# A change to a kernel

A Trainium2 kernel in Tile for eight cores. Each change is traced through the code before it is run; then its result is given, and at the end why.

## The inputs

From the reference program:

~~~python
D_MODEL = 1024
BATCH = 1
SEQ = 256
DEPTH = 1
EPS = 1e-6
CONV_K = 4
SSD_D_INNER = 2 * D_MODEL
SSD_HEAD_DIM = 64
SSD_HEADS = SSD_D_INNER // SSD_HEAD_DIM
SSD_GROUPS = 4
SSD_STATE = 128
SSD_CHUNK = 128
SSD_XBC = SSD_D_INNER + 2 * SSD_GROUPS * SSD_STATE
GDN_HEADS = 8
GDN_HEAD_DIM = 128
GDN_DIM = GDN_HEADS * GDN_HEAD_DIM
GDN_CHUNK = 64
MOE_GROUPS = 4
MOE_EXPERTS_PER_GROUP = 4
MOE_EXPERTS = MOE_GROUPS * MOE_EXPERTS_PER_GROUP
MOE_TOP_K = 2
MOE_D_FF = 512
SPLIT_SIZES = (SSD_D_INNER, SSD_XBC, SSD_HEADS, 3 * GDN_DIM, GDN_HEADS, GDN_HEADS, GDN_DIM, 2 * D_MODEL)
IN_PROJ_DIM = SSD_D_INNER + SSD_XBC + SSD_HEADS + 3 * GDN_DIM + 2 * GDN_HEADS + GDN_DIM + 2 * D_MODEL
kernel_name = 'hybrid_ssd_gdn_hier_moe'
~~~

The reference program's inputs, by name, type and shape, before any split over the cores:

~~~text
x: bfloat16 [1, 256, 1024]
ln1_w: bfloat16 [1, 1024]
w_in: bfloat16 [1, 1024, 11312]
ssd_conv_w: bfloat16 [1, 4, 3072]
ssd_conv_b: bfloat16 [1, 3072]
ssd_dt_bias: bfloat16 [1, 32]
ssd_a_log: bfloat16 [1, 32]
ssd_d: bfloat16 [1, 32]
ssd_norm_w: bfloat16 [1, 2048]
w_ssd_proj: bfloat16 [1, 2048, 1024]
gdn_conv_w: bfloat16 [1, 4, 3072]
gdn_dt_bias: bfloat16 [1, 8]
gdn_a_log: bfloat16 [1, 8]
gdn_norm_w: bfloat16 [1, 128]
w_gdn_proj: bfloat16 [1, 1024, 1024]
b_merge: bfloat16 [1, 2048]
w_out: bfloat16 [1, 1024, 1024]
ln2_w: bfloat16 [1, 1024]
moe_w_group: bfloat16 [1, 1024, 4]
moe_b_group: bfloat16 [1, 4]
moe_w_expert: bfloat16 [1, 1024, 16]
moe_b_expert: bfloat16 [1, 16]
moe_w_gate: bfloat16 [1, 16, 1024, 512]
moe_w_up: bfloat16 [1, 16, 1024, 512]
moe_w_down: bfloat16 [1, 16, 512, 1024]
final_norm_w: bfloat16 [1024]
~~~

## The kernel

This version passes the check below. Parts that the changes do not touch are left out, as marked.

~~~python
from collections import deque
from contextlib import ExitStack
import concourse.bass as bass
import concourse.tile as tile
from concourse import mybir
from concourse.kernels.custom_comms.mesh import (
    tile_mesh_allgather_device,
    tile_mesh_alltoall_device,
)
F32 = mybir.dt.float32
BF = mybir.dt.bfloat16
H = mybir.dt.float16
AF = mybir.ActivationFunctionType
ALU = mybir.AluOpType
AX = mybir.AxisListType
ALLC = ("core_a", "core_b", "hbm")
GROUPS = [list(range(8))]
O_Z, O_XBC = 0, 2048
O_B, O_C = O_XBC + 2048, O_XBC + 2048 + 512
O_DT = 5120
O_Q = 5152
O_A = O_Q + 3072
O_ZG = O_A + 16
O_G = O_ZG + 1024
def input_shard_spec():
    return {
        "ssd_dt_bias": (None, ALLC),
        "ssd_a_log": (None, ALLC),
# ... lines 29 to 41 left out
def kernel(tc, ins, outs):
    nc = tc.nc
    out = outs[0]
    V, S, G, T = nc.vector, nc.scalar, nc.gpsimd, nc.tensor
    x = ins["x"]
    win = ins["w_in"]
    with ExitStack() as ctx:
# ... lines 49 to 52 left out
        pp = ctx.enter_context(tc.psum_pool(name="pp", bufs=4))
        def ps(shape, dtype=F32, tag="ps"):
            return pp.tile(shape, dtype, tag=tag, name=tag)
        def pf(shape, dtype=F32):
            return ps(shape, dtype, "pf")
        def st(shape, dtype, name, keep=False):
            return (sb if keep else cur[0]).tile(shape, dtype, name=name)
        def mm(o, l, r, start=True, stop=True):
            return T.matmul(o, lhsT=l, rhs=r, start=start, stop=stop)
        def tt(eng, o, a, b, op):
            return eng.tensor_tensor(out=o, in0=a, in1=b, op=op)
        def ts(eng, o, a, s1, op0, s2=None, op1=None):
            if op1 is None:
                eng.tensor_scalar(out=o, in0=a, scalar1=s1, scalar2=None, op0=op0)
            else:
                eng.tensor_scalar(out=o, in0=a, scalar1=s1, scalar2=s2, op0=op0, op1=op1)
        def stt(o, a, s, b, op0, op1, **kw):
            return V.scalar_tensor_tensor(out=o, in0=a, scalar=s, in1=b, op0=op0, op1=op1, **kw)
        def act(o, i, f, **kw):
            S.activation(out=o, in_=i, func=f, **kw)
# ... lines 73 to 88 left out
        evS = st([128, 8, 42], F32, "evS", keep=True)
        ones = st([128, 128], F32, "ones", keep=True)
        V.memset(ones[:], 1.0)
        warmt = st([128, 256], H, "warmt", keep=True)
        V.memset(warmt[:], 0.0)
# ... lines 94 to 103 left out
        def warm(n, t=None):
            p = pf([128, 256])
            t = warmt if t is None else t
            for _ in range(n):
                mm(p[:], t[:, 0:128], t[:, 0:256])
        def sel(name, pattern, cm, base, op, src=None, keep=False, w=128, dtype=F32):
            t = st([128, w], dtype, name, keep=keep)
            s_ = ones[:, 0:w] if src is None else src[:]
            o_ = t[:]
            if len(pattern) > 1:
                s_ = s_.rearrange("p (a b) -> p a b", b=pattern[1][1])
                o_ = o_.rearrange("p (a b) -> p a b", b=pattern[1][1])
            G.affine_select(out=o_, in_=s_, pattern=pattern, compare_op=op, fill=0.0, base=base, channel_multiplier=cm)
            return t
        pid = nc.partition_id()
        vpid = nc.vector.partition_id()
        early = st([128, 1], F32, "early")
        V.tensor_copy(early[:], ones[:, bass.ds(vpid, 1)])
        grp = pid // 2
        def wload(off, n, name, mult):
            t = st([128, 8, n], BF, name)
            nc.sync.dma_start(out=t[:], in_=win[0, :, bass.ds(off + mult, n)].rearrange("(k p) c -> p k c", p=128))
            return t
        ET = mybir.EngineType
        ctx.enter_context(tc.manual_schedule(engines={ET.SP}))
        D = nc.sync.dma_start
        D(out=x_sb[0][:], in_=x[0, 0:128, :])
# ... lines 131 to 173 left out
        def wload_moe(t, name, e, pat):
            D(out=t[:], in_=ins[name][0, e].rearrange(pat, p=128))
# ... lines 176 to 180 left out
        with tc.manual_schedule(engines={ET.Pool}):
            idb = sel("idb", [[1, 128]], -1, 0, ALU.is_equal, keep=True, dtype=BF)
            ident = sel("ident", [[1, 128]], -1, 0, ALU.is_equal, keep=True)
            idh = sel("idh", [[1, 128]], -1, 0, ALU.is_equal, keep=True, dtype=H)
            U = sel("U", [[1, 128]], -1, 0, ALU.is_ge, dtype=H)
            SG = sel("SG", [[-1, 128]], 1, 0, ALU.is_gt, dtype=H)
            bd0 = sel("bd0", [[-16, 8], [0, 16]], 1, 0, ALU.is_ge, src=SG, dtype=H)
            mA = sel("mA", [[16, 8], [0, 16]], -1, 15, ALU.is_ge, src=bd0, dtype=H)
            SU = sel("SU", [[1, 128]], -1, -1, ALU.is_ge, keep=True, dtype=H)
            mN = st([128, 128], H, "mN")
# ... lines 191 to 203 left out
        def proj(w, c0, alloc):
            p = alloc([128, 256])
            for k in range(8):
                mm(p[:], w[:, k, c0:c0 + 128], uT[:, k, :], k == 0, k == 7)
            return p
        ctx.enter_context(tc.manual_schedule(engines={ET.PE, ET.DVE, ET.Activation}))
        pool_order = ExitStack()
        pool_order.enter_context(tc.manual_schedule(engines={ET.Pool}))
        warm(18)
        lps = pf([128, 8], BF)
# ... lines 214 to 216 left out
        act(alrow[:], brow[:, 8:13], AF.Exp)
        S.copy(ln1T[:], lps[:])
        dgx = st([128, 2, 128], F32, "dgx")
        for k in range(8):
            p = (ps if k % 2 else pf)([128, 256], BF)
            for i in range(2):
                T.transpose(p[:, i * 128:(i + 1) * 128], x_sb[i][:, k * 128:(k + 1) * 128], idb[:])
            if k % 2 == 0:
                ts(V, uT[:, k, :], p[:], ln1T[:, k:k + 1], ALU.mult)
            else:
                act(uT[:, k, :], p[:], AF.Copy, scale=ln1T[:, k:k + 1])
        for i in range(2):
# ... lines 229 to 231 left out
        def halves(dst, src, n):
            p = pf([128, n], BF)
            T.transpose(p[:], src[:], idb[:n, :n])
            ts(V, dst[:], p[:], 0.5, ALU.mult)
        aps = pf([128, 2, 5])
        mm(aps[:, 0, :], ones[0:1, :], alrow[:])
        mm(aps[:, 1, :], onesh[0:1, :], brow[:, 0:5])
        class Part:
            def __init__(self, w, c0, alloc):
                self.w, self.c0, self.p, self.k = w, c0, alloc([128, 256]), 0
            def go(self, n):
                for k in range(self.k, self.k + n):
                    mm(self.p[:], self.w[:, k, self.c0:self.c0 + 128], uT[:, k, :], k == 0, k == 7)
                self.k += n
                return self.p
        pk_ = Part(wk, 0, ps)
        pk_.go(6)
        halves(vTA, vecA, 12)
        p = ps([128, 256])
        mm(p[:], ones[:], dgx[:].rearrange("p i t -> p (i t)"))
        rB = st([128, 256], F32, "rB")
        S.copy(rB[:], p[:])
        pk = pk_.go(2)
        bias5 = st([128, 5], F32, "bias5")
        S.copy(bias5[:], aps[:, 1, :])
        alb = st([128, 5], F32, "alb")
        S.copy(alb[:], aps[:, 0, :])
        def diags(vT, r0, name, eng):
            d = st([128, 4, 128], H, name)
            tt(eng, d[:], idh[:].unsqueeze(1).to_broadcast([128, 4, 128]),
               vT[:, r0:r0 + 4].unsqueeze(2).to_broadcast([128, 4, 128]), ALU.mult)
            return d
        def evict(p, name, dtype=H):
            o = st([128, 256], dtype, name)
            tt(V, o[:], p[:], rB[:], ALU.mult)
            return o
        def conv(pr, d, bias, alloc):
            p = alloc([128, 256])
            for j in range(4):
                mm(p[:, j:256], d[:, 3 - j, :], pr[:, 0:256 - j], j == 0, j == 3 and bias is None)
            if bias is not None:
                mm(p[:], brow2[:, bias:bias + 128], halfr[:], False, True)
            return p
        def th_(p, scale=1.0):
            t = tmp.tile([128, 256], F32, name="th")
            act(t[:], p[:], AF.Tanh, scale=scale)
            return t
        def sil(t, p, name, dtype=H):
            o = st([128, 256], dtype, name)
            stt(o[:], t[:], 1.0, p[:], ALU.add, ALU.mult)
            return o
        dk_ = diags(vTA, 4, "dk", V)
        prk = evict(pk, "prk")
# ... lines 285 to 322 left out
        for c in range(2):
            junk = tmp.tile([128, 128], F32, name="junk")
            stt(junk[:], kkqk[:, 0, c, :], 1.0, ident[:], ALU.mult, ALU.mult, accum_out=ssk[:, c:c + 1])
        ts(V, ssk[:], ssk[:], 1e-6, ALU.add)
        tt(G, rk[:], ssk[:], mhalf[:], ALU.pow)
        bc2 = lambda m: m[:].unsqueeze(1).to_broadcast([128, 2, 128])
        kkA = st([128, 2, 128], F32, "kkA")
        kkN = st([128, 2, 128], F32, "kkN")
# ... lines 331 to 334 left out
        D_ = {}
# ... lines 336 to 362 left out
        DL = st([128, 2, 128], F32, "DL")
# ... lines 364 to 372 left out
        KDA = st([128, 2, 128], F32, "KDA")
        KDN = st([128, 2, 128], F32, "KDN")
        for c in range(2):
            stt(KDA[:, c, :], kkA[:, c, :], rkb[:, c:c + 1], bcp[:, c, :], ALU.mult, ALU.mult)
        A = st([128, 2, 128], H, "A")
        N = st([128, 2, 128], H, "N")
# ... lines 379 to 383 left out
        F = {}
# ... lines 385 to 396 left out
        AT = st([128, 2, 128], H, "AT")
        S.copy(AT[:], atp[:])
        W0T = st([128, 2, 128], H, "W0T")
        tt(V, W0T[:], atp[:], idh[:].unsqueeze(1).to_broadcast([128, 2, 128]), ALU.add)
# ... lines 401 to 403 left out
        def pair(o, l, r, start=True, stop=True):
            for c in range(2):
                mm(o[:, c, :], l[:, c, :], r[:, c, :], start, stop)
        def pair_plus(o, base, l, r):
            for c in range(2):
                mm(o[:, c, :], idh[:], base[:, c, :], True, False)
                mm(o[:, c, :], l[:, c, :], r[:, c, :], False, True)
        def hev(p, name, eng):
            o = st([128, 2, 128], H, name)
            if eng is S:
                S.copy(o[:], p)
            elif eng is None:
                V.tensor_copy(o[:, 0, :], p[:, 0, :])
                S.copy(o[:, 1, :], p[:, 1, :])
            else:
                eng.tensor_copy(o[:], p)
            return o
        def f_conv(name, pr, bias):
            F["c" + name] = conv(pr, D_[name], bias, pf)
            return th_(F["c" + name])
        p = ps([128, 2, 2, 128])
        pair(p[:, 0], AT, A)
# ... lines 426 to 466 left out
        R = st([128, 384], H, "R")
# ... lines 468 to 472 left out
        WT = hev(p[:], "WT", None)
# ... lines 474 to 483 left out
        X = hev(p[:, 0], "X", S)
        XT = hev(p[:, 1], "XT", V)
# ... lines 486 to 488 left out
        def yev(p, name):
            o = st([128, 384], H, name)
            S.copy(o[:, 0:128], p[:, 0:128])
            V.tensor_copy(o[:, 128:384], p[:, 128:384])
            return o
        def ystep(lT, y):
            p = ps([128, 384])
            for c, cs in enumerate((slice(0, 128), slice(128, 384))):
                mm(p[:, cs], idh[:], y[:, cs], True, False)
                mm(p[:, cs], lT[:, c, :], y[:, cs], False, True)
            return p
        Y0 = yev(py0, "Y0")
        x0 = Part(wx, 0, pf)
# ... lines 502 to 508 left out
        py = ystep(XT, Y0)
# ... lines 510 to 516 left out
        for c in range(2):
            junk = tmp.tile([128, 128], F32, name="junk")
# ... lines 519 to 524 left out
        py = ystep(X2T, Y1)
# ... lines 526 to 532 left out
        py = ystep(X4T, Y2)
# ... lines 534 to 541 left out
        tt(G, rq[:], ssq[:], mhalf[:], ALU.pow)
        Eh = st([128, 1024], H, "Eh", keep=True)
        eh0 = st([4, 256], F32, "eh0")
        eh = st([4, 256], BF, "eh")
        G.affine_select(out=eh0[:].rearrange("p (a b) -> p a b", b=128), in_=ones[0:4, :].unsqueeze(1).to_broadcast([4, 2, 128]), pattern=[[128, 2], [1, 128]], compare_op=ALU.is_ge, fill=0.0, base=0, channel_multiplier=-64)
        G.affine_select(out=eh[:], in_=eh0[:], pattern=[[-1, 256]], compare_op=ALU.is_ge, fill=0.0, base=63, channel_multiplier=64)
        mineY0 = st([128, 256], H, "mineY0", keep=True)
# ... lines 549 to 562 left out
        nw1T = st([128, 128], H, "nw1T")
        S.copy(nw1T[:], wtp[:])
        op = [ps([128, 128]) for _ in range(2)]
        mm(op[0][:], aqk[:, 0, :], Y3[:, 0:128])
        pzg = evict(zg_.p, "pzg", F32)
        thx0 = f_conv("xT0", prx0, 0)
        p = ps([128, 128])
        mm(p[:], idh[:], Y3[:, 128:256], True, False)
        mm(p[:], nw1T[:], s1[:], False, True)
        vn1 = st([128, 128], H, "vn1")
        V.tensor_copy(vn1[:], p[:])
        sso = st([128, 2], F32, "sso")
        ro = st([128, 2], F32, "ro")
        on = st([128, 2, 128], F32, "on")
        ts(V, rq[:], rq[:], 128.0 ** -0.5, ALU.mult)
        stt(msc[:], rq[:], 1.0 / 128, rq[:], ALU.mult, ALU.mult)
        def o_norm(c):
            junk = tmp.tile([128, 128], F32, name="junk")
            act(junk[:], op[c][:], AF.Square, accum_out=sso[:, c:c + 1])
            ts(V, sso[:, c:c + 1], sso[:, c:c + 1], msc[:, c:c + 1], ALU.mult, 1e-6, ALU.add)
            return tt(G, ro[:, c:c + 1], sso[:, c:c + 1], mhalf[:, 0:1], ALU.pow)
        def o_fin(c):
            ts(V, on[:, c, :], op[c][:], ro[:, c:c + 1], ALU.mult, rq[:, c:c + 1], ALU.mult)
# ... lines 586 to 591 left out
        thzg = th_(pzg, 0.5)
        mm(op[1][:], qd1[:], s1[:], True, False)
        xdt = st([128, 2, 4, 64], H, "xdt")
        MT = st([128, 2, 4, 128], H, "MT")
        cdec = st([128, 4, 128], H, "cdec")
        def f_seg(c):
            p = pf([128, 4, 128])
            for q in range(2):
                mm(p[:], SG[:], rUh[q][c][:], q == 0, q == 1)
            act(Lm[:, c], p[:], AF.Exp)
        mm(op[1][:], aqk[:, 1, :], vn1[:], False, True)
        F["xT0"] = sil(thx0, F["cxT0"], "xT0")
        o_norm(1)
# ... lines 605 to 611 left out
        B0 = st([128, 128], H, "B0")
        S.copy(B0[:], bp[:])
        o_fin(0)
        f_seg(0)
# ... lines 616 to 635 left out
        def f_x(c):
            xp = (ps if c else pf)([128, 4, 64], H)
            for j in range(2):
                T.transpose(xp[:, 2 * j:2 * j + 2, :], F[f"xT{j}"][:, c * 128:(c + 1) * 128], idh[:])
            tt(V, xdt[:, c], xp[:], sp[:, c, 0:4].unsqueeze(2).to_broadcast([128, 4, 64]), ALU.mult)
# ... lines 641 to 644 left out
        Dv = st([128, 2], F32, "Dv")
        S.copy(Dv[:], dps3[:, 0:2])
        dD = st([128, 2, 128], H, "dD")
        for j in range(2):
# ... lines 649 to 659 left out
        def y_part(j):
            yp = ps([128, 256])
            for c in range(2):
                cs = slice(c * 128, (c + 1) * 128)
                for hh in range(2):
                    h = 2 * j + hh
                    rows = slice(64 * hh, 64 * hh + 64)
                    mm(yp[rows, cs], dD[:, j, rows], F[f"xT{j}"][:, cs], True, False)
                    mm(yp[rows, cs], xdt[:, c, h, :], MT[:, c, h, :], False, c == 0)
                    if c:
                        mm(yp[rows, cs], stt_[:, h * 64:(h + 1) * 64], cdec[:, h, :], False, True)
            return yp
        def y_fin(j, yp):
            yf = st([128, 256], F32, f"yf{j}")
            tt(V, yf[:], yp[:], F[f"zT{j}"][:], ALU.mult)
            act(ysq[:, j, :], yf[:], AF.Square, scale=0.5)
            if j == 0:
                act(mineY0[:], yf[:], AF.Copy, scale=vTB[:, 0:1])
            else:
                ts(V, mineY1[:, 0:256], yf[:], vTB[:, 1:2], ALU.mult)
        z1 = Part(wz, 128, pf)
# ... lines 681 to 683 left out
        stt_ = st([128, 256], H, "stt")
        S.copy(stt_[:], p[:])
        thz0 = th_(pz0, 0.5)
        z1.go(4)
# ... lines 688 to 710 left out
        wload_moe(wup[1], "moe_w_up", 1, "(k p) f -> p k f")
        G.memset(Eh[:], 0.0)
        pool_order.close()
        gate = []
        for j in range(2):
            p = evict(g1_.p if j == 0 else proj(wg2, 0, pf), f"pg{j}", F32)
            o = st([128, 256], F32, f"gate{j}", keep=True)
            act(o[:], p[:], AF.Tanh, scale=0.5, bias=vTB[:, 3 + j:4 + j])
# ... lines 719 to 740 left out
        V.tensor_reduce(out=ssy[:], in_=evYf[:, :, 128:130].rearrange("p r i -> p i r"), axis=AX.X, op=ALU.add)
        ts(V, ssy[:], ssy[:], 1.0 / 2048, ALU.mult, 1e-6, ALU.add)
        tt(G, rsy[:], ssy[:], mhalf[:], ALU.pow)
        dg = st([128, 2, 128], F32, "dg")
        ts(V, dg[:, 0, :], ident[:], rsy[:, 0:1], ALU.mult)
        act(dg[:, 1, :], ident[:], AF.Copy, scale=rsy[:, 1:2])
        py = ps([128, 256])
        p = ps([128, 256])
        for r in range(8):
            mm(py[:], wsp[:, 2 * r, :], evY0[:, r, :], r == 0, False)
        for r in range(8):
            mm(py[:], wsp[:, 2 * r + 1, :], evY1[:, r, 0:256], False, r == 7)
        mm(p[:], ones[:], dg[:].rearrange("p i t -> p (i t)"))
        gpy = st([128, 256], F32, "gpy")
        stt(gpy[:], gate[0][:], 1.0, py[:], ALU.add, ALU.mult)
        m1 = st([128, 256], F32, "m1")
        tt(V, m1[:], gpy[:], p[:], ALU.mult)
        mg = st([128, 256], H, "mg")
        stt(mg[:], m1[:], 0.5, m2[:], ALU.mult, ALU.add)
        tile_mesh_allgather_device(tc, ev2[:], mg[:], "R p f -> S p R f", replica_groups=GROUPS, stream="m")
        seli = [st([128, 32], BF, f"seli{i}", keep=True) for i in range(2)]
        id16 = st([128, 16], F32, "id16")
        id32 = st([128, 32], F32, "id32")
        Qm = st([128, 4, 32], F32, "Qm", keep=True)
        sel4 = st([4, 4, 32], BF, "sel4")
        fnw = st([128, 256], F32, "fnw", keep=True)
        V.tensor_reduce(out=id16[:], in_=ident[:].rearrange("p (r t) -> p t r", t=16), axis=AX.X, op=ALU.add)
        for i in range(2):
            V.memset(seli[i][:], 0.0)
            V.tensor_copy(seli[i][:].rearrange("p (t i) -> p i t", i=2)[:, i, :], id16[:])
        V.tensor_reduce(out=id32[:], in_=ident[:].rearrange("p (q m) -> p m q", m=32), axis=AX.X, op=ALU.add)
        V.tensor_copy(Qm[:], id32[:].unsqueeze(1).to_broadcast([128, 4, 32]))
        V.tensor_copy(sel4[:], ident[0:4, 0:4].unsqueeze(2).to_broadcast([4, 4, 32]))
        V.tensor_copy(Eh[:, bass.ds(vpid * 128, 128)], idh[:])
        act(mhalf2[:], mhalf[:, 0:1], AF.Silu)
        iot = st([128, 128], F32, "iot", keep=True)
        p = ps([128, 128])
        mm(p[:], onesh[:], SU[:])
        S.copy(iot[:], p[:])
        warm(11, mg)
        p = ps([128, 256])
        mm(p[:], sel4[:].rearrange("a b c -> a (b c)"), fn4[:])
        S.copy(fnw[:], p[:])
        hp = ps([128, 256])
        for r in range(8):
            mm(hp[:], wo[:, r, :], ev2[:, r, :], r == 0, False)
        for i in range(2):
            mm(hp[:, i * 128:(i + 1) * 128], xown[:, i, :], idb[:], False, i == 1)
        warm(8, mg)
        mine3 = st([128, 256], H, "mine3")
        act(mine3[:], hp[:], AF.Copy, scale=vTB[:, 5:6])
        pool2 = ExitStack()
        pool2.enter_context(tc.manual_schedule(engines={ET.Pool}))
        ch = ExitStack()
        cch = ch.enter_context(tc.collective(replica_groups=GROUPS, shared_outs=[ev3[:], evS[:], evT[:]], sems=3, stream="h"))
        cch.remote_dma_broadcast_einops(ev3[:], mine3[:], remote_sem=cch.sems[0], repeat="R p f -> S p R f")
        hT = st([128, 256], F32, "hT")
        V.tensor_copy(hT[:], hp[:])
        hsq = st([128, 256], F32, "hsq")
        act(hsq[:], hp[:], AF.Square)
        hTv = hT[:].rearrange("p (t i) -> p i t", i=2)
        hsv = hsq[:].rearrange("p (t i) -> p i t", i=2)
        lp = ps([128, 2, 21])
        for i in range(2):
            mm(lp[:, i, 0:20], hTv[:, i, :], wrf[:])
            mm(lp[:, i, 20:21], hsv[:, i, :], ones[:, 0:1])
        mineS = st([128, 42], F32, "mineS")
        V.tensor_copy(mineS[:], lp[:].rearrange("p i c -> p (i c)"))
        cch.remote_dma_broadcast_einops(evS[:], mineS[:], remote_sem=cch.sems[1], repeat="R p f -> S p R f")
        tp = ps([128, 2, 128], H)
        for i in range(2):
            T.transpose(tp[:, i, :], mine3[:].rearrange("p (t i) -> p i t", i=2)[:, i, :], idh[:])
        mineT = st([128, 256], H, "mineT")
        V.tensor_copy(mineT[:], tp[:].rearrange("p i t -> p (i t)"))
        cch.remote_dma_broadcast_einops(evT[:], mineT[:], remote_sem=cch.sems[2], repeat="R p f -> S p R f")
        hH = st([128, 256], H, "hH")
        S.copy(hH[:], hp[:])
        hHv = hH[:].rearrange("p (t i) -> p i t", i=2)
        cch.wait_inc(cch.sems[0], 16, acquire=[ev3[:]])
        cch.wait_inc(cch.sems[1], 16, acquire=[evS[:]])
        gu = {}
        def gemm(f, only=None):
            fs = slice(f * 128, (f + 1) * 128)
            p = gu[f] if f in gu else pf([128, 2, 256])
            for w, j in ((wgt, 0), (wup, 1)):
                if only not in (None, j):
                    continue
                for k in range(8):
                    mm(p[:, j, :], w[0][:, k, fs], ev3[:, k, :], k == 0, k == 7)
            gu[f] = p
        gemm(0)
        gemm(1, 0)
        lg = st([128, 2, 20], F32, "lg")
        lgs = st([128, 2], F32, "lgs")
        evSv = evS[:].rearrange("p r (i c) -> p i c r", i=2)
        V.tensor_reduce(out=lgs[:], in_=evSv[:, :, 20, :], axis=AX.X, op=ALU.add)
        ms = st([128, 2], F32, "ms")
        ts(V, ms[:], lgs[:], 1.0 / 1024, ALU.mult, 1e-6, ALU.add)
        for i in range(2):
            V.tensor_reduce(out=lg[:, i, :], in_=evSv[:, i, 0:20, :], axis=AX.X, op=ALU.add)
        for e in range(2):
            V.tensor_copy(wdn[e][0:1, 0, 0:1], lgs[0:1, 0:1])
            wload_moe(wdn[e], "moe_w_down", e, "(k p) f -> p k f")
        r2 = st([128, 2], F32, "r2")
        tt(G, r2[:], ms[:], mhalf[:], ALU.pow)
        cch.wait_inc(cch.sems[2], 16, acquire=[evT[:]])
        ch.close()
        d3 = st([128, 128, 2], F32, "d3")
        gemm(1, 1)
        L = st([128, 2, 20], F32, "L")
        cat = st([128, 2, 3], F32, "cat")
        def bc(ap, n):
            return ap.to_broadcast([128, 2, n])
        rq_ = deque()
        def R_(f):
            rq_.append(f)
        def first_max(src, name, also={}):
            mx = st([128, 2, 1], F32, name + "mx")
            eq = st([128, 2, 4], F32, name + "eq")
            key = st([128, 2, 4], F32, name + "key")
            kmx = st([128, 2, 1], F32, name + "kmx")
            oh = st([128, 2, 4], F32, name + "oh")
            steps = [lambda: V.tensor_reduce(out=mx[:], in_=src, axis=AX.X, op=ALU.max),
                     lambda: tt(V, eq[:], src, bc(mx[:], 4), ALU.is_equal),
                     lambda: tt(V, key[:], eq[:], prio[:].unsqueeze(1).to_broadcast([128, 2, 4]), ALU.mult),
                     lambda: V.tensor_reduce(out=kmx[:], in_=key[:], axis=AX.X, op=ALU.max),
                     lambda: tt(V, oh[:], key[:], bc(kmx[:], 4), ALU.is_equal)]
            for n, f in enumerate(steps):
                R_(f)
                if n + 1 in also:
                    R_(also[n + 1])
            return mx, oh
        def route(n):
            for _ in range(n):
                if rq_:
                    rq_.popleft()()
        for i in range(2):
            R_(lambda i=i: stt(L[:, i, :], lg[:, i, :], r2[:, i:i + 1], rbb[:], ALU.mult, ALU.add))
        gmx, goh = first_max(L[:, :, 0:4], "g")
        ge = st([128, 2, 4], F32, "ge")
        gs = st([128, 2, 1], F32, "gs")
        sl4 = st([128, 2, 4, 4], F32, "sl4")
        sl = st([128, 2, 4], F32, "sl")
        gd = st([128, 2, 4], F32, "gd")
        den = st([128, 2, 1], F32, "den")
        mgh = st([128, 2], H, "mgh")
        rc0 = st([128, 256], F32, "rc0")
        route(3)
        ts(V, d3[:, :, 0], ident[:], r2[:, 0:1], ALU.mult)
        route(1)
        tt(V, ge[:], L[:, :, 0:4], bc(gmx[:], 4), ALU.subtract)
        act(ge[:], ge[:], AF.Tanh, scale=0.5)
        route(1)
        ts(V, d3[:, :, 1], ident[:], r2[:, 1:2], ALU.mult)
        route(2)
        V.tensor_copy(mgh[:], goh[:, :, bass.ds(vpid // 2, 1)].rearrange("p i o -> p (i o)"))
        rcp = ps([128, 256])
        mm(rcp[:], ones[:], d3[:].rearrange("p t i -> p (t i)"))
        S.copy(rc0[:], rcp[:])
        for i in range(2):
            R_(lambda i=i: tt(V, sl4[:, i].rearrange("p e g -> p g e"), L[:, i, 4:20].rearrange("p (g e) -> p g e", g=4),
                              goh[:, i, :].unsqueeze(2).to_broadcast([128, 4, 4]), ALU.mult))
        R_(lambda: ts(V, gd[:], ge[:], -1.0, ALU.mult, 1.0, ALU.add))
        R_(lambda: V.tensor_reduce(out=sl[:], in_=sl4[:], axis=AX.X, op=ALU.add))
        m1x, oh1 = first_max(sl[:], "e1", {1: lambda: V.reciprocal(gd[:], gd[:]),
                                           2: lambda: stt(ge[:], ge[:], 1.0, gd[:], ALU.add, ALU.mult),
                                           3: lambda: V.tensor_reduce(out=gs[:], in_=ge[:], axis=AX.X, op=ALU.add),
                                           4: lambda: V.reciprocal(den[:], gs[:]),
                                           5: lambda: stt(den[:], den[:], 0.5, r2m[:].unsqueeze(2), ALU.mult, ALU.mult)})
        slm = st([128, 2, 4], F32, "slm")
        R_(lambda: stt(slm[:], oh1[:], -1e30, sl[:], ALU.mult, ALU.add))
        m2x, oh2 = first_max(slm[:], "e2")
        ee = st([128, 2, 1], F32, "ee")
        cg = st([128, 2, 4], F32, "cg")
        sg1 = st([128, 2, 4], F32, "sg1")
        R_(lambda: tt(V, ee[:], m1x[:], m2x[:], ALU.subtract))
        R_(lambda: act(ee[:], ee[:], AF.Tanh, scale=0.5))
        R_(lambda: tt(V, cg[:], oh1[:], oh2[:], ALU.add))
        R_(lambda: tt(V, sg1[:], oh1[:], oh2[:], ALU.subtract))
        R_(lambda: tt(V, cg[:], cg[:], bc(den[:], 4), ALU.mult))
        R_(lambda: tt(V, sg1[:], sg1[:], bc(den[:], 4), ALU.mult))
        vodd = (vpid % 2) * 2
        for i in range(2):
            R_(lambda i=i: stt(cat[:, i, 1:3], sg1[:, i, bass.ds(vodd, 2)], ee[:, i, :], cg[:, i, bass.ds(vodd, 2)], ALU.mult, ALU.add))
        raw, hh, hc = {}, {}, {}
        def glu_a(f):
            t1 = tmp2.tile([128, 256], F32, name="t1")
            tt(V, t1[:], gu[f][:, 0, :], rc0[:], ALU.mult)
            raw[f] = tmp2.tile([128, 256], F32, name="t1s")
            act(raw[f][:], t1[:], AF.Silu)
        def glu_b(f):
            hh[f] = st([128, 256], F32, f"hh{f}")
            tt(V, hh[f][:], gu[f][:, 1, :], raw[f][:], ALU.mult)
        class Sparse:
            def __init__(self, s0):
                self.s0, self.t = s0, lambda shape, dtype, name: st(shape, dtype, f"{name}{s0}")
            def onehot(self):
                self.P = self.t([128, 2, 128], H, "P")
                self.Pf = self.t([128, 2, 128], F32, "Pf")
                io = iot
                if self.s0:
                    io = self.t([128, 128], F32, "io")
                    ts(V, io[:], iot[:], float(self.s0), ALU.add)
                for i in range(2):
                    ts(V, self.P[:, i, :], io[:], pos[:, i:i + 1], ALU.is_equal, mg_[:, i:i + 1], ALU.mult)
                G.tensor_copy(self.Pf[:], self.P[:])
            def gather(self, allocs=(pf, pf, pf, pf)):
                self.xg = [self.t([128, 4, 128], H, f"xg{g}") for g in range(2)]
                for g in range(2):
                    for b in range(2):
                        p = allocs[2 * g + b]([128, 2, 128])
                        for r in range(2):
                            for i in range(2):
                                mm(p[:, r, :], evT[:, 4 * g + 2 * b + r, i * 128:(i + 1) * 128], self.P[:, i, :], i == 0, i == 1)
                        (V.tensor_copy if b else S.copy)(self.xg[g][:, 2 * b:2 * b + 2, :], p[:])
            def back(self):
                p = pf([128, 2, 128], H)
                for i in range(2):
                    T.transpose(p[:, i, :], self.P[:, i, :], idh[:])
                self.PT, self.pt_ = self.t([128, 2, 128], H, "PT"), p
            def back2(self):
                S.copy(self.PT[:], self.pt_[:])
            def gate1(self):
                self.gp = pf([128, 512])
                for k in range(8):
                    mm(self.gp[:], self.xg[k // 4][:, k % 4, :], wgt[1][:, k, :], k == 0, k == 7)
            def up1(self):
                self.up_ = pf([128, 512])
                for k in range(8):
                    mm(self.up_[:], self.xg[k // 4][:, k % 4, :], wup[1][:, k, :], k == 0, k == 7)
            def glu1a(self):
                self.sg = self.t([128, 512], F32, "sg")
                act(self.sg[:], self.gp[:], AF.Silu, scale=self.sc[:, 0:1])
            def cscale(self, p):
                for i in range(2):
                    mm(p, self.Pf[:, i, :], cat[:, i, :], i == 0, i == 1)
                self.sc = self.t([128, 3], F32, "sc")
                V.tensor_copy(self.sc[:], p)
            def glu1b(self):
                self.hs = self.t([128, 512], BF, "hs")
                stt(self.hs[:], self.up_[:], self.sc[:, 2:3], self.sg[:], ALU.mult, ALU.mult)
            def gemm0(self, j):
                if j == 0:
                    self.gu0 = pf([128, 2, 256])
                for k in range(8):
                    mm(self.gu0[:, j, :], self.xg[k // 4][:, k % 4, :], (wgt, wup)[j][0][:, k, 256:512], k == 0, k == 7)
            def glu0(self):
                sg0 = self.t([128, 256], F32, "sg0")
                act(sg0[:], self.gu0[:, 0, :], AF.Silu, scale=self.sc[:, 0:1])
                self.hs0 = self.t([128, 256], BF, "hs0")
                stt(self.hs0[:], self.gu0[:, 1, :], self.sc[:, 1:2], sg0[:], ALU.mult, ALU.mult)
            def turn(self, src, n):
                p = pf([128, n, 128], BF)
                for f in range(n):
                    T.transpose(p[:, f, :], src[:, f * 128:(f + 1) * 128], idb[:])
                o = self.t([128, n, 128], BF, f"hsT{n}")
                S.copy(o[:], p[:])
                return o
            def down(self, a, b):
                self.ys = self.t([128, 1024], H, "ys")
                for n in range(2):
                    p = pf([128, 512])
                    ns = slice(n * 512, (n + 1) * 512)
                    for f in range(4):
                        mm(p[:], a[:, f, :], wdn[1][:, f, ns], f == 0, False)
                    for f in range(2):
                        mm(p[:], b[:, f, :], wdn[0][:, 2 + f, ns], False, f == 1)
                    if n == 0:
                        V.tensor_copy(self.ys[:, ns], p[:])
                    else:
                        S.copy(self.ys[:, ns], p[:])
            def scatter(self, i, n, stop):
                mm(yy[i, n][:], self.PT[:, i, :], self.ys[:, n * 512:(n + 1) * 512], False, stop)
        pps = ps([128, 3])
        mg_ = st([128, 2], F32, "mg_")
        V.tensor_copy(mg_[:], mgh[:])
        route(4)
        r2m = st([128, 2], F32, "r2m")
        mm(pps[:, 0:1], SU[:], mgh[:, 0:1])
        mm(pps[:, 1:2], SU[:], mgh[:, 1:2], True, False)
        mm(pps[:, 1:2], onesh[:], mgh[:, 0:1], False, True)
        for i in range(2):
            mm(pps[:, 2:3], onesh[:], mgh[:, i:i + 1], i == 0, i == 1)
        yy = {}
        def open_y(i):
            for n in range(2):
                yy[i, n] = ps([128, 512])
                mm(yy[i, n][:], hHv[:, i, :], Eh[:, n * 512:(n + 1) * 512], True, False)
        open_y(0)
        pos = st([128, 3], F32, "pos")
        V.tensor_copy(pos[:], pps[:])
        cnt = st([1, 1], mybir.dt.int32, "cnt")
        sp0 = Sparse(0)
        sp0.onehot()
        glu_a(0)
        sp0.gather((pf, pf, ps, ps))
        V.tensor_copy(cnt[:], pos[0:1, 2:3])
        tt(V, r2m[:], r2[:], mg_[:], ALU.mult)
        route(3)
        glu_b(0)
        glu_a(1)
        route(4)
        glu_b(1)
        sp0.gate1()
        open_y(1)
        sp0.up1()
        sp0.back()
        V.tensor_copy(cat[:, :, 0], r2[:])
        route(100)
        sp0.back2()
        sp0.cscale(pf([128, 3])[:])
        sp0.glu1a()
        d4 = st([128, 128, 2], F32, "d4")
        for i in range(2):
            ts(V, d4[:, :, i], ident[:], cat[:, i, 1:2], ALU.mult)
        sp0.gemm0(0)
        crp = pf([128, 256])
        mm(crp[:], ones[:], d4[:].rearrange("p t i -> p (t i)"))
        cr = st([128, 256], F32, "cr")
        S.copy(cr[:], crp[:])
        sp0.glu1b()
        for f in range(2):
            hc[f] = st([128, 256], BF, f"hc{f}")
            tt(G if f else V, hc[f][:], hh[f][:], cr[:], ALU.mult)
        sp0.gemm0(1)
        sp0.glu0()
        def down(i, n):
            for f in range(2):
                mm(yy[i, n][:], hc[f][:].rearrange("p (t i) -> p i t", i=2)[:, i, :], wdn[0][:, f, n * 512:(n + 1) * 512], False, False)
        ta = sp0.turn(sp0.hs, 4)
        down(0, 0)
        down(0, 1)
        rcnt = nc.values_load(cnt[0:1, 0:1], min_val=0, max_val=256)
        with tc.If(rcnt > 128):
            sp1 = Sparse(128)
            sp1.onehot()
            sp1.gather()
            sp1.back()
            sp1.back2()
            sp1.gate1()
            sp1.up1()
            sp1.cscale(pf([128, 3])[:])
            sp1.glu1a()
            sp1.glu1b()
            sp1.gemm0(0)
            sp1.gemm0(1)
            sp1.glu0()
            sp1.down(sp1.turn(sp1.hs, 4), sp1.turn(sp1.hs0, 2))
            for i in range(2):
                for n in range(2):
                    sp1.scatter(i, n, False)
        pool2.close()
        tb = sp0.turn(sp0.hs0, 2)
        down(1, 0)
        sp0.down(ta, tb)
        ysb = st([128, 2, 1024], BF, "ysb")
        sp0.scatter(0, 0, True)
        S.copy(ysb[:, 0, 0:512], yy[0, 0][:])
        down(1, 1)
        sp0.scatter(0, 1, True)
        V.tensor_copy(ysb[:, 0, 512:1024], yy[0, 1][:])
        for n in range(2):
            sp0.scatter(1, n, True)
            S.copy(ysb[:, 1, n * 512:(n + 1) * 512], yy[1, n][:])
        with tc.collective(replica_groups=GROUPS, shared_outs=[rv[0][:], rv[1][:]], sems=2, stream="r") as cc:
            for i in range(2):
                cc.remote_dma_broadcast_einops(rv[i][:], ysb[:, i, :], remote_sem=cc.sems[i], rearrange="R (S p) d -> S (R p) d")
            for i in range(2):
                cc.wait_inc(cc.sems[i], 16, acquire=[rv[i][:]])
        p = ps([128, 256])
        for q in range(4):
            for i in range(2):
                mm(p[32 * q:32 * q + 32, :], seli[i][:], rv[i][:, q * 256:(q + 1) * 256], i == 0, i == 1)
        fsq = st([128, 256], F32, "fsq")
        fs_ = st([128, 1], F32, "fs")
        act(fsq[:], p[:], AF.Square, accum_out=fs_[:])
        fp = ps([128, 1])
        mm(fp[:], Qm[:].rearrange("p a b -> p (a b)"), fs_[:])
        fv = st([128, 1], F32, "fv")
        ts(V, fv[:], fp[:], 1.0 / 1024, ALU.mult, 1e-6, ALU.add)
        fr = st([128, 1], F32, "fr")
        tt(G, fr[:], fv[:], mhalf[:, 0:1], ALU.pow)
        fo = st([128, 256], BF, "fo")
        stt(fo[:], p[:], fr[:], fnw[:], ALU.mult, ALU.mult)
        tile_mesh_allgather_device(tc, ev4[:], fo[:], "R p f -> S p R f", replica_groups=GROUPS, stream="f")
        for q in range(4):
            dst = out[0, :, q * 256:(q + 1) * 256].rearrange("(r m) c -> m r c", m=32)
            (nc.sync if q % 2 == 0 else nc.scalar).dma_start(out=dst, in_=ev4[32 * q:32 * q + 32, :, :])
~~~

## The check

Each version is built for the chip and then run in the instruction-level simulator with its race detector on. The run must end, and the outputs must be finite and agree with the reference within bounds. A version can fail by a data race, a semaphore race, a deadlock, NaN or inf, wrong values, a read of memory that it has not written, or a refusal by the build. The simulator fills memory that was never written with NaN and refuses most reads of bytes that still belong to an earlier tile. Tile gives a tile its slot at its first write; tiles of one tag take their slots in the order in which the code first writes them, while other ready work may be reordered; a deadlock over slots is found when the kernel is built.

## Change 1, to the kernel above

~~~diff
--- before.py
+++ after.py
@@ -894,9 +894,6 @@
         ts(V, d3[:, :, 1], ident[:], r2[:, 1:2], ALU.mult)
         route(2)
         V.tensor_copy(mgh[:], goh[:, :, bass.ds(vpid // 2, 1)].rearrange("p i o -> p (i o)"))
-        rcp = ps([128, 256])
-        mm(rcp[:], ones[:], d3[:].rearrange("p t i -> p (t i)"))
-        S.copy(rc0[:], rcp[:])
         for i in range(2):
             R_(lambda i=i: tt(V, sl4[:, i].rearrange("p e g -> p g e"), L[:, i, 4:20].rearrange("p (g e) -> p g e", g=4),
                               goh[:, i, :].unsqueeze(2).to_broadcast([128, 4, 4]), ALU.mult))
@@ -932,7 +929,8 @@
             hh[f] = st([128, 256], F32, f"hh{f}")
             tt(V, hh[f][:], gu[f][:, 1, :], raw[f][:], ALU.mult)
         class Sparse:
-            def __init__(self, s0):
+            def __init__(self, s0, al):
+                self.al = al
                 self.s0, self.t = s0, lambda shape, dtype, name: st(shape, dtype, f"{name}{s0}")
             def onehot(self):
                 self.P = self.t([128, 2, 128], H, "P")
@@ -944,28 +942,30 @@
                 for i in range(2):
                     ts(V, self.P[:, i, :], io[:], pos[:, i:i + 1], ALU.is_equal, mg_[:, i:i + 1], ALU.mult)
                 G.tensor_copy(self.Pf[:], self.P[:])
-            def gather(self, allocs=(pf, pf, pf, pf)):
+            def gather(self, allocs=None, also=None):
                 self.xg = [self.t([128, 4, 128], H, f"xg{g}") for g in range(2)]
                 for g in range(2):
                     for b in range(2):
-                        p = allocs[2 * g + b]([128, 2, 128])
+                        p = (allocs[2 * g + b] if allocs else self.al)([128, 2, 128])
                         for r in range(2):
                             for i in range(2):
                                 mm(p[:, r, :], evT[:, 4 * g + 2 * b + r, i * 128:(i + 1) * 128], self.P[:, i, :], i == 0, i == 1)
+                        if b and also:
+                            also()
                         (V.tensor_copy if b else S.copy)(self.xg[g][:, 2 * b:2 * b + 2, :], p[:])
             def back(self):
-                p = pf([128, 2, 128], H)
+                p = self.al([128, 2, 128], H)
                 for i in range(2):
                     T.transpose(p[:, i, :], self.P[:, i, :], idh[:])
                 self.PT, self.pt_ = self.t([128, 2, 128], H, "PT"), p
             def back2(self):
                 S.copy(self.PT[:], self.pt_[:])
             def gate1(self):
-                self.gp = pf([128, 512])
+                self.gp = self.al([128, 512])
                 for k in range(8):
                     mm(self.gp[:], self.xg[k // 4][:, k % 4, :], wgt[1][:, k, :], k == 0, k == 7)
             def up1(self):
-                self.up_ = pf([128, 512])
+                self.up_ = self.al([128, 512])
                 for k in range(8):
                     mm(self.up_[:], self.xg[k // 4][:, k % 4, :], wup[1][:, k, :], k == 0, k == 7)
             def glu1a(self):
@@ -981,7 +981,7 @@
                 stt(self.hs[:], self.up_[:], self.sc[:, 2:3], self.sg[:], ALU.mult, ALU.mult)
             def gemm0(self, j):
                 if j == 0:
-                    self.gu0 = pf([128, 2, 256])
+                    self.gu0 = self.al([128, 2, 256])
                 for k in range(8):
                     mm(self.gu0[:, j, :], self.xg[k // 4][:, k % 4, :], (wgt, wup)[j][0][:, k, 256:512], k == 0, k == 7)
             def glu0(self):
@@ -990,7 +990,7 @@
                 self.hs0 = self.t([128, 256], BF, "hs0")
                 stt(self.hs0[:], self.gu0[:, 1, :], self.sc[:, 1:2], sg0[:], ALU.mult, ALU.mult)
             def turn(self, src, n):
-                p = pf([128, n, 128], BF)
+                p = self.al([128, n, 128], BF)
                 for f in range(n):
                     T.transpose(p[:, f, :], src[:, f * 128:(f + 1) * 128], idb[:])
                 o = self.t([128, n, 128], BF, f"hsT{n}")
@@ -999,7 +999,7 @@
             def down(self, a, b):
                 self.ys = self.t([128, 1024], H, "ys")
                 for n in range(2):
-                    p = pf([128, 512])
+                    p = self.al([128, 512])
                     ns = slice(n * 512, (n + 1) * 512)
                     for f in range(4):
                         mm(p[:], a[:, f, :], wdn[1][:, f, ns], f == 0, False)
@@ -1021,65 +1021,76 @@
         mm(pps[:, 1:2], onesh[:], mgh[:, 0:1], False, True)
         for i in range(2):
             mm(pps[:, 2:3], onesh[:], mgh[:, i:i + 1], i == 0, i == 1)
+        rcp = ps([128, 256])
+        mm(rcp[:], ones[:], d3[:].rearrange("p t i -> p (t i)"))
+        S.copy(rc0[:], rcp[:])
         yy = {}
-        def open_y(i):
-            for n in range(2):
-                yy[i, n] = ps([128, 512])
-                mm(yy[i, n][:], hHv[:, i, :], Eh[:, n * 512:(n + 1) * 512], True, False)
-        open_y(0)
+        def open_y(i, n):
+            yy[i, n] = ps([128, 512])
+            mm(yy[i, n][:], hHv[:, i, :], Eh[:, n * 512:(n + 1) * 512], True, False)
+        open_y(0, 0)
         pos = st([128, 3], F32, "pos")
         V.tensor_copy(pos[:], pps[:])
         cnt = st([1, 1], mybir.dt.int32, "cnt")
-        sp0 = Sparse(0)
+        sp0 = Sparse(0, pf)
         sp0.onehot()
-        glu_a(0)
-        sp0.gather((pf, pf, ps, ps))
         V.tensor_copy(cnt[:], pos[0:1, 2:3])
         tt(V, r2m[:], r2[:], mg_[:], ALU.mult)
-        route(3)
+        sp0.gather((pf, pf, ps, ps), lambda: route(4))
+        open_y(0, 1)
+        rcnt = nc.values_load(cnt[0:1, 0:1], engines=(ET.PE, ET.Activation, ET.DVE, ET.Pool, ET.SP), min_val=0, max_val=256)
+        route(2)
+        glu_a(0)
+        route(4)
         glu_b(0)
         glu_a(1)
-        route(4)
-        glu_b(1)
+        route(6)
         sp0.gate1()
-        open_y(1)
+        open_y(1, 0)
+        open_y(1, 1)
         sp0.up1()
-        sp0.back()
         V.tensor_copy(cat[:, :, 0], r2[:])
         route(100)
-        sp0.back2()
+        d4 = st([128, 128, 2], F32, "d4")
+        for i in range(2):
+            ts(V, d4[:, :, i], ident[:], cat[:, i, 1:2], ALU.mult)
+        glu_b(1)
         sp0.cscale(pf([128, 3])[:])
         sp0.glu1a()
-        d4 = st([128, 128, 2], F32, "d4")
-        for i in range(2):
-            ts(V, d4[:, :, i], ident[:], cat[:, i, 1:2], ALU.mult)
-        sp0.gemm0(0)
         crp = pf([128, 256])
         mm(crp[:], ones[:], d4[:].rearrange("p t i -> p (t i)"))
         cr = st([128, 256], F32, "cr")
         S.copy(cr[:], crp[:])
+        sp0.gemm0(0)
+        sp0.back()
+        sp0.back2()
         sp0.glu1b()
         for f in range(2):
             hc[f] = st([128, 256], BF, f"hc{f}")
             tt(G if f else V, hc[f][:], hh[f][:], cr[:], ALU.mult)
         sp0.gemm0(1)
-        sp0.glu0()
         def down(i, n):
             for f in range(2):
                 mm(yy[i, n][:], hc[f][:].rearrange("p (t i) -> p i t", i=2)[:, i, :], wdn[0][:, f, n * 512:(n + 1) * 512], False, False)
-        ta = sp0.turn(sp0.hs, 4)
-        down(0, 0)
-        down(0, 1)
-        rcnt = nc.values_load(cnt[0:1, 0:1], min_val=0, max_val=256)
         with tc.If(rcnt > 128):
-            sp1 = Sparse(128)
+            banks = [pf([128, 512]) for _ in range(3)]
+            nb = [0]
+            def bank(shape, dtype=F32):
+                a = banks[nb[0] % 3][:]
+                nb[0] += 1
+                if dtype != F32:
+                    a = a.bitcast(dtype)
+                if len(shape) == 2:
+                    return a[:, 0:shape[1]]
+                return a[:, 0:shape[1] * shape[2]].rearrange("p (a b) -> p a b", b=shape[2])
+            sp1 = Sparse(128, bank)
             sp1.onehot()
             sp1.gather()
             sp1.back()
             sp1.back2()
             sp1.gate1()
             sp1.up1()
-            sp1.cscale(pf([128, 3])[:])
+            sp1.cscale(bank([128, 3])[:])
             sp1.glu1a()
             sp1.glu1b()
             sp1.gemm0(0)
@@ -1090,6 +1101,10 @@
                 for n in range(2):
                     sp1.scatter(i, n, False)
         pool2.close()
+        ta = sp0.turn(sp0.hs, 4)
+        sp0.glu0()
+        down(0, 0)
+        down(0, 1)
         tb = sp0.turn(sp0.hs0, 2)
         down(1, 0)
         sp0.down(ta, tb)
~~~

### Trace

1. Hunks in order.
   - The `rcp` tile (tag `ps`), its matmul over `d3` and `S.copy(rc0[:], rcp[:])` leave the place after `mgh`.
   - `Sparse.__init__` takes an allocator `al`. `gather`, `back`, `gate1`, `up1`, `gemm0`, `turn` and `down` use it instead of `pf`. `gather` gains `also`.
   - The `rcp` group returns after the `pps` matmuls, and `open_y` takes (i, n).
   - `cnt` and `r2m` are written before the gather. `values_load` moves up and gets `engines=`. The `route` counts, `glu_a`, `glu_b`, `back`, `d4` and `gemm0` are reordered.
   - In the If, three `pf` tiles `banks` are rotated by `bank()`, with `bitcast` for 2-byte outputs.
   - `ta`, `glu0`, `down(0, 0)` and `down(0, 1)` move behind the If.

2. Is `rc0` read before the moved copy? Its only reader is `tt(V, t1[:], gu[f][:, 0, :], rc0[:], ALU.mult)` in `glu_a`. `glu_a(0)` now follows the gather, after `S.copy(rc0[:], rcp[:])`. Both columns of `d3` are written by DVE before `mgh`, so the matmul reads finished data.

3. `ps` slots (4). `hp`, `lp` and `tp` have their last readers before `pps`. First writes then run `pps`, `rcp`, `yy00`, gather A, which fills four. Gather B needs one back: `V.tensor_copy(pos[:], pps[:])` stands before `onehot` on DVE and depends only on PE work already issued, so `pps` frees. `yy01` takes `rcp`'s slot after the `rc0` copy, which stands before the gather's copies on ACT. `yy10` and `yy11` need A and B, whose copies into `xg[1]` precede `gate1`, and PE issues `gate1` before `open_y(1, 0)`. Four `yy` tiles then fill the tag until the scatter phase. No cycle arises.

4. `pf` slots (4) up to the If. `gu[0]` and `gu[1]` hold two, and gather g=0 holds two. `gp` and `up_` take the two gather slots once the `xg[0]` copies are done. The `cscale` tile needs `gu[0]`, last read by `glu_b(0)`, which is earlier in DVE order. `crp` needs `gu[1]`, last read by `glu_b(1)`, now placed before `cscale`; that needs `raw[1]`, an ACT instruction issued before `glu1a`. `gu0` from `gemm0(0)` can take the `cscale` tile's slot after the `sc` copy, or `gp`'s after `glu1a`. `back` takes another such slot. No waiter stands ahead of its own releaser on any fixed-order engine.

5. What is live in `pf` at the If? `gp` was read by `glu1a`, `up_` by `glu1b`, `crp` by `S.copy(cr...)`, the transpose tile by `back2`, and the `cscale` tile by the copy to `sc`. Only `sp0.gu0` lives on, because `glu0` moved behind the If. One plus three `banks` is four, exactly the tag's count. A fifth tile inside the If would have no releaser; are there any? `sp1.cscale(bank([128, 3])[:])` and every `self.al` call go through `bank`, and `scatter` uses the existing `yy`. None is left.

6. Rotation in the If, by `nb`. Gather takes 0, 1, 2, 0 (the first use of 0 was copied to `xg[0]` first). `back` takes 1 and `back2` empties it at once. `gate1` takes 2 and `up1` takes 0. `cscale` takes 1, copied to `sc` at once. `glu1a` then reads bank 2 and `glu1b` reads bank 0. `gemm0(0)` takes 2 after `gp` was consumed, and j=1 reuses that tile without another call. `glu0` empties it. The turns take 0 and 1, each copied inside `turn`. `down` takes 2, then 0, by then the copied turn tile. No live value is overwritten, and each reuse is a write after a read of the same tile, which dependency tracking sees.

7. Shapes from `bank`. `[128, 512]` F32 is 2048 bytes, one bank. `bitcast` to a 2-byte dtype gives 1024 columns. `turn` with n=4 needs 512 of them, and `back` needs 256. `gu0` as [2, 256] fills 512 F32 columns. The returned access pattern is indexed as `p[:, r, :]` and `p[:]`, as a tile would be. Transpose outputs keep the input's 2-byte dtype, as the Trainium skill's PSUM page requires, with unit step, even runs and a start at the bank's first byte, so each element lands at its own address.

8. Accumulation flags. Do groups in one bank clobber each other, now that tiles are reused? The PSUM page says a first matmul clears bits over the whole bank on the written quadrants, so two open groups there would lose sums. In `gather`, r=0 closes before r=1 starts; in `gemm0`, the j=0 group has its eight matmuls before j=1 starts. The `yy` tiles each own a bank, opened by `open_y` and only added to afterwards. `sp1.scatter(..., False)` runs before `down(0, 0)` now, but addition with start False is order-free and the closing scatter is still last.

9. `route` counts. Seven entries are consumed before `mgh`. Then 28 are queued: `sl4` twice, `gd`, `sl`; ten of `e1` with its extras; `slm`; five of `e2`; eight final. `route(4)` takes the first four. `also` runs at b=1 for g=0 and g=1: `mx`, reciprocal `gd`, `eq`, `ge`; then `key`, `gs`, `kmx`, reciprocal `den`. `route(2)` takes `oh` and the `den` product, which reads `r2m`. Is `r2m` written by then? `tt(V, r2m[:], r2[:], mg_[:], ALU.mult)` now stands before the gather, so yes. The next four are `slm` and `e2`'s `mx`, `eq`, `key`; six bring `kmx`, `oh`, `ee`, tanh, `cg`, `sg1`; `route(100)` takes the last four, including both `cat` columns.

10. `cat` readers: `d4` reads `cat[:, i, 1:2]` after `route(100)`, and `cscale` reads all three columns after the column-0 copy. `hc` needs `hh[1]`, from `glu_b(1)`, before it. `raw[1]` is allocated after `glu_b(0)` has read `raw[0]`, so even one slot of that tag would do. The bufs of `tmp2` are in an omitted part.

11. The early `values_load`: `cnt` is written by DVE before the gather, and five engines read it after `open_y(0, 1)`. Does PE stall in a cycle? The copy depends on `pos` only, and DVE reaches it before anything that needs PE's later work. SP's preceding `wdn` loads wait on DVE writes of `lgs`, long issued. All five engines that meet the If are named, so each has the value. Acceptance of the `engines` keyword is not shown by printed lines; `ET.PE`, `ET.Activation`, `ET.DVE`, `ET.Pool` and `ET.SP` are all names used elsewhere.

12. After the If: `ta` takes a `pf` slot freed from `banks`, `glu0` frees `gu0`, and `tb` and the two tiles of `down` follow with free slots. `sp0.ys` needs both `ta` and `tb`, issued before. `pool2.close()` keeps its place after the If. `hs`, `PT` and `gu0` are all written outside the branch, so a skipped branch leaves no unwritten read.

13. Weighing. No order, slot count or data dependence breaks. The riskiest access is `sp0.gu0` held across the If beside three `banks`; it closes with `a = banks[nb[0] % 3][:]`, which keeps the branch to three slots. Lesser doubts are the builder's handling of `bitcast` views and of `engines=`. The forecast is a pass.

Verdict before the run: it passes the check (chance of passing: 82 in 100).

### Result

The version passed the check.

## Why change 1 passed

A near version deadlocked:

~~~text
concourse.bass_interp.DeadlockException: Deadlock detected!
Tile pf_1397 (needed by I-1387, BassTileConditionalBlock from kernel.py::1074) is waiting for a slot of tag 'pf' (without tag= or offset=, a tile's tag is its name) of pool 'pp' (bufs=4); only 1 of that tag's slots is held (by pf_1359), but this control-flow block can't start until as many are free as its body uses.
If the tiles on a line above must be live at the same time, raise bufs= for their tag or give some of them another tag.
Core 0, ins I-1509, InstMatmult from kernel.py::994 deadlocked waiting for instruction I-1387, BassTileConditionalBlock from kernel.py::1074 to start in instruction I-1509
[cut]
~~~

From that version to this one:

~~~diff
--- before.py
+++ after.py
@@ -930,5 +930,6 @@
             tt(V, hh[f][:], gu[f][:, 1, :], raw[f][:], ALU.mult)
         class Sparse:
-            def __init__(self, s0):
+            def __init__(self, s0, al):
+                self.al = al
                 self.s0, self.t = s0, lambda shape, dtype, name: st(shape, dtype, f"{name}{s0}")
             def onehot(self):
@@ -942,9 +943,9 @@
                     ts(V, self.P[:, i, :], io[:], pos[:, i:i + 1], ALU.is_equal, mg_[:, i:i + 1], ALU.mult)
                 G.tensor_copy(self.Pf[:], self.P[:])
-            def gather(self, allocs=(pf, pf, pf, pf), also=None):
+            def gather(self, allocs=None, also=None):
                 self.xg = [self.t([128, 4, 128], H, f"xg{g}") for g in range(2)]
                 for g in range(2):
                     for b in range(2):
-                        p = allocs[2 * g + b]([128, 2, 128])
+                        p = (allocs[2 * g + b] if allocs else self.al)([128, 2, 128])
                         for r in range(2):
                             for i in range(2):
@@ -954,5 +955,5 @@
                         (V.tensor_copy if b else S.copy)(self.xg[g][:, 2 * b:2 * b + 2, :], p[:])
             def back(self):
-                p = pf([128, 2, 128], H)
+                p = self.al([128, 2, 128], H)
                 for i in range(2):
                     T.transpose(p[:, i, :], self.P[:, i, :], idh[:])
@@ -961,9 +962,9 @@
                 S.copy(self.PT[:], self.pt_[:])
             def gate1(self):
-                self.gp = pf([128, 512])
+                self.gp = self.al([128, 512])
                 for k in range(8):
                     mm(self.gp[:], self.xg[k // 4][:, k % 4, :], wgt[1][:, k, :], k == 0, k == 7)
             def up1(self):
-                self.up_ = pf([128, 512])
+                self.up_ = self.al([128, 512])
                 for k in range(8):
                     mm(self.up_[:], self.xg[k // 4][:, k % 4, :], wup[1][:, k, :], k == 0, k == 7)
@@ -981,5 +982,5 @@
             def gemm0(self, j):
                 if j == 0:
-                    self.gu0 = pf([128, 2, 256])
+                    self.gu0 = self.al([128, 2, 256])
                 for k in range(8):
                     mm(self.gu0[:, j, :], self.xg[k // 4][:, k % 4, :], (wgt, wup)[j][0][:, k, 256:512], k == 0, k == 7)
@@ -990,5 +991,5 @@
                 stt(self.hs0[:], self.gu0[:, 1, :], self.sc[:, 1:2], sg0[:], ALU.mult, ALU.mult)
             def turn(self, src, n):
-                p = pf([128, n, 128], BF)
+                p = self.al([128, n, 128], BF)
                 for f in range(n):
                     T.transpose(p[:, f, :], src[:, f * 128:(f + 1) * 128], idb[:])
@@ -999,5 +1000,5 @@
                 self.ys = self.t([128, 1024], H, "ys")
                 for n in range(2):
-                    p = pf([128, 512])
+                    p = self.al([128, 512])
                     ns = slice(n * 512, (n + 1) * 512)
                     for f in range(4):
@@ -1032,5 +1033,5 @@
         V.tensor_copy(pos[:], pps[:])
         cnt = st([1, 1], mybir.dt.int32, "cnt")
-        sp0 = Sparse(0)
+        sp0 = Sparse(0, pf)
         sp0.onehot()
         V.tensor_copy(cnt[:], pos[0:1, 2:3])
@@ -1073,5 +1074,15 @@
                 mm(yy[i, n][:], hc[f][:].rearrange("p (t i) -> p i t", i=2)[:, i, :], wdn[0][:, f, n * 512:(n + 1) * 512], False, False)
         with tc.If(rcnt > 128):
-            sp1 = Sparse(128)
+            banks = [pf([128, 512]) for _ in range(3)]
+            nb = [0]
+            def bank(shape, dtype=F32):
+                a = banks[nb[0] % 3][:]
+                nb[0] += 1
+                if dtype != F32:
+                    a = a.bitcast(dtype)
+                if len(shape) == 2:
+                    return a[:, 0:shape[1]]
+                return a[:, 0:shape[1] * shape[2]].rearrange("p (a b) -> p a b", b=shape[2])
+            sp1 = Sparse(128, bank)
             sp1.onehot()
             sp1.gather()
@@ -1080,5 +1091,5 @@
             sp1.gate1()
             sp1.up1()
-            sp1.cscale(pf([128, 3])[:])
+            sp1.cscale(bank([128, 3])[:])
             sp1.glu1a()
             sp1.glu1b()
~~~

The place most easily broken was tag `pf` (four slots) at `with tc.If(rcnt > 128):`. `sp0.gu0` is still live there, because its only reader, `sp0.glu0()`, now stands after the branch.

The message gives the deciding rule: "this control-flow block can't start until as many are free as its body uses". In the near version every PSUM tile of `sp1` except the existing `yy` was a new `pf` tile. That makes thirteen allocations: four in `gather`, one each in `back`, `gate1`, `up1`, `cscale` and `gemm0`, two in `turn`, two in `down`. By the message one held slot was enough to block the start, so the body's use of `pf` counted as all four.

The holder `pf_1359` is likely `sp0.gu0`; the message gives no Python name. Its release lay behind the block, which in turn waited for the slot. The stuck `InstMatmult` stands on the `T.transpose` line of `turn`.

Here `banks = [pf([128, 512]) for _ in range(3)]` holds the body to three `pf` tiles, and `a = banks[nb[0] % 3][:]` serves all thirteen requests from them. Three plus `gu0` is four. Each bank's earlier value has been read before the rotation returns to it.

The near version's deadlock is one over slots, which is found when the kernel is built; neither version was run on a chip.

The trace in hindsight. Step 5 decided it: `gu0` plus three banks, with every other request in the body going through `bank`. Step 6's rotation and step 9's counts (7 consumed, 28 queued, 4 left for `route(100)`) recount correctly.

One reason in step 5 is false: "A fifth tile inside the If would have no releaser". The near version's thirteen `pf` tiles were each read inside the body, so they had releasers; the block failed because its slots must be free before it starts. The trace had the right count without that rule. Step 7's "a start at the bank's first byte" holds only for the first transpose into each view; each later one starts 256 bytes further on, which is still a 4-byte boundary, so its conclusion stands.

Steps 11 and 13 left `engines=` and `bitcast` open; the pass settles that the builder accepts both. Step 10 allowed for the unseen `tmp2` bufs and did not rest on them.

To carry over. When work that releases a slot is moved behind a `tc.If`, add the slots still held at the branch by tiles that the body does not use to the slots the body uses of the same tag. Apart from the slots that its tiles already hold, as `yy` does here, the block needs all of its slots free before it starts, even if its own tiles would free one another.
